# A change to a kernel

A Trainium2 kernel in Tile. Each change is traced through the code before it is run; then its result is given, and at the end why.

## The inputs

From the reference program:

~~~python
D_MODEL = 1024
BATCH = 1
SEQ = 512
DEPTH = 1
DEC_BATCH = 8
DEC_SEQ = 16
PAST_LEN = 128
CHUNK = 64
QBLOCK = 128
ROPE_THETA = 10000.0
LN_EPS = 1e-5
GLA_HEADS = 4
GLA_DK = D_MODEL // 2 // GLA_HEADS
GLA_DV = D_MODEL // GLA_HEADS
GLA_GATE_RANK = 16
GLA_TAU = 16.0
DSA_HEADS = 8
DSA_KV_HEADS = 2
DSA_HEAD_DIM = D_MODEL // DSA_HEADS
IDX_HEADS = 8
IDX_DIM = 64
TOPK_MAX = 256
IDX_W_SCALE = (IDX_HEADS ** -0.5) * (IDX_DIM ** -0.5)
N_GROUPS = 4
EXPERTS_PER_GROUP = 4
N_EXPERTS = N_GROUPS * EXPERTS_PER_GROUP
D_EXPERT = 256
TOP_K_IN_GROUP = 2
ALPHA = (2 * DEPTH) ** 0.25
BETA = (8 * DEPTH) ** -0.25
_SPLIT_SIZES = (GLA_HEADS * GLA_DK, GLA_HEADS * GLA_DK, GLA_HEADS * GLA_DV, GLA_HEADS * GLA_DV, GLA_GATE_RANK,
                DSA_HEADS * DSA_HEAD_DIM, DSA_KV_HEADS * DSA_HEAD_DIM, DSA_KV_HEADS * DSA_HEAD_DIM,
                IDX_HEADS * IDX_DIM, IDX_DIM, IDX_HEADS, D_MODEL, D_MODEL)
D_IN_PROJ = sum(_SPLIT_SIZES)
~~~

The reference program's inputs, by name, type and shape:

~~~text
x_prompt: float32 [1, 512, 1024]
x_sample: float32 [8, 16, 1024]
state_gla: float32 [1, 8, 4, 128, 256]
cache_k: float32 [1, 8, 128, 2, 128]
cache_v: float32 [1, 8, 128, 2, 128]
cache_k_idx: float32 [1, 8, 128, 64]
w_in: float32 [1, 1024, 7256]
w_gla_gate_up: float32 [1, 16, 512]
b_gla_gate: float32 [1, 512]
gla_norm_g: float32 [1, 256]
gla_norm_b: float32 [1, 256]
w_branch_gla: float32 [1, 1024, 1024]
w_branch_dsa: float32 [1, 1024, 1024]
w_out: float32 [1, 1024, 1024]
ln1_g: float32 [1, 1024]
ln1_b: float32 [1, 1024]
w_router_group: float32 [1, 1024, 4]
b_router_group: float32 [1, 4]
w_router_expert: float32 [1, 4, 1024, 4]
b_router_expert: float32 [1, 4, 4]
w_expert_gate: float32 [1, 16, 1024, 256]
w_expert_up: float32 [1, 16, 1024, 256]
w_expert_down: float32 [1, 16, 256, 1024]
ln2_g: float32 [1, 1024]
ln2_b: float32 [1, 1024]
~~~

## The kernel

This version passes the check below. Parts that the changes do not touch are left out, as marked.

~~~python
import math
from contextlib import ExitStack
import numpy as np
import concourse.bass as bass
import concourse.tile as tile
from concourse import mybir
F32 = mybir.dt.float32
F32R = mybir.dt.float32r
I32 = mybir.dt.int32
U32 = mybir.dt.uint32
AF = mybir.ActivationFunctionType
ALU = mybir.AluOpType
AX = mybir.AxisListType
PSUM = bass.MemoryType.PSUM
P = 128
D = 1024
KC = 8
SEQ = 512
NSEQ = 8
TDEC = 16
T = 640
NT = 5
# ... lines 23 to 26 left out
PAST = 128
E = 16
DE = 256
EPS = 1e-5
ALPHA = 2.0 ** 0.25
# ... lines 32 to 36 left out
_UNITS = []
# ... lines 38 to 47 left out
UIDX = {n: i for i, n in enumerate(_UNITS)}
def _rope_tables(dim):
    half = dim // 2
    inv = np.power(np.float32(10000.0), -np.arange(half, dtype=np.float32) / np.float32(half)).astype(np.float32)
    pos = np.concatenate([np.arange(SEQ), np.tile(PAST + np.arange(TDEC), NSEQ)]).astype(np.float32)
    ang = (inv[:, None] * pos[None, :]).astype(np.float32)
    return np.cos(ang).astype(np.float32), np.sin(ang).astype(np.float32)
def _constants():
# ... lines 56 to 72 left out
    c["mask0"] = np.where((j < 64) & (i >= 64), NEG, 0.0)
    c["blk"] = np.where(j // 16 != i // 16, -2e38, 0.0)
    c["dmask"] = (j % 16 == i % 16) * np.float32(IDX_SCALE)
    c["hrep"] = (j == i // 16)
    q = np.arange(4)[None, :, None]
# ... lines 78 to 92 stand in the diff
    w_in = inp["w_in"][0]
    def fm(c):
        return c.reshape(KC, P, P).transpose(1, 0, 2).reshape(P, D)
    def tm(c, half):
        return c[half * 512:(half + 1) * 512].reshape(4, P, 256).transpose(1, 0, 2).reshape(P, D)
# ... lines 98 to 117 left out
    A = {}
# ... lines 119 to 140 left out
        A[g] = np.concatenate([c[n] for n in names], 1)
    return {k: np.ascontiguousarray(v, dtype=np.float32) for k, v in A.items()}
_OUTS = [(T, D), (H, P, DV), (NSEQ, H, P, DV), (P, 2, T), (T, 256), (IDXD, T)]
# ... lines 144 to 151 left out
class Body:
    def __init__(self, tc, A, O, dbg=None, stop=None):
        self.tc, self.nc, self.A, self.O = tc, tc.nc, A, O
        self.dbg = dbg or {}
        self.stop = stop
# ... lines 157 to 162 stand in the diff
        p = self.tc.tile_pool(name=name, bufs=bufs, **kw)
        self.stack.append(p)
        return p.__enter__(), p
    def close(self, p):
        self.stack.remove(p)
        p.__exit__(None, None, None)
    def dump(self, name, ap):
        if name in self.dbg:
            self.nc.sync.dma_start(self.dbg[name], ap)
    def pump(self, n=1):
        for _ in range(n):
# ... lines 174 to 180 left out
        for _ in range(n):
# ... lines 182 to 189 left out
    def consts(self, pool, group):
        names = dict(_CGROUPS)[group]
        c = _constants()
        width = sum(c[n].shape[1] for n in names)
        t = pool.tile([P, width], F32, name=f"c_{group}")
        self.nc.sync.dma_start(t, self.A[group])
        o, r = 0, {}
        for n in names:
            w = c[n].shape[1]
            r[n] = t[:, o:o + w]
            o += w
# ... lines 201 to 221 stand in the diff
        mm = self.nc.tensor.matmul
# ... lines 223 to 225 left out
    def fm(self, name, x, spans):
        hi, lo = self.load_w(name)
        xh, xl = x
        res = []
        for t0, n in spans:
            ps = self.pj.tile([P, 512], F32, tag="pj", name=f"pj_{name}_{t0}")[:, :n]
# ... lines 232 to 236 left out
    def tm(self, name, x):
        w = [self.load_w(name + "a")]
        w.append(self.load_w(name + "b"))
        xh, xl = x
        ps = None
        for t in range(NT):
            if t % 2 == 0:
                ps = self.pj.tile([P, 2, 256], F32, tag="pj", name=f"pj_{name}_{t}")
            o = ps[:, t % 2]
            for k in range(KC):
                hi, lo = w[k // 4]
# ... lines 248 to 253 left out
        self.nc.vector.tensor_tensor(lo, src, hi.bitcast(F32), op=ALU.subtract)
    def rsqrt(self, pool, var, n, tag):
        nc = self.nc
        v = pool.tile([P, n], F32, tag=tag + "v", name=tag + "v")
        y = pool.tile([P, n], F32, tag=tag + "y", name=tag + "y")
        u = pool.tile([P, n], F32, tag=tag + "u", name=tag + "u")
        nc.vector.tensor_scalar(v, var, EPS, None, op0=ALU.add)
        nc.vector.tensor_scalar(y.bitcast(I32), v.bitcast(I32), -0.5, float(0x5F3759DF), op0=ALU.mult, op1=ALU.add)
        for _ in range(3):
            nc.vector.scalar_tensor_tensor(u, y, -0.5, y, op0=ALU.mult, op1=ALU.mult)
            nc.vector.tensor_tensor(u, u, v, op=ALU.mult)
            nc.vector.scalar_tensor_tensor(y, u, 1.5, y, op0=ALU.add, op1=ALU.mult)
        return y
    def run(self):
        self.phases()
        while self.stack:
            self.close(self.stack[-1])
    def phases(self):
# ... lines 272 to 277 stand in the diff
        self.gp0, _gp0 = self.pool("gp0")
# ... lines 279 to 285 stand in the diff
        self.index_proj()
# ... lines 287 to 289 left out
        self.close(_ip)
        self.bg2 = [self.index_select()]
# ... lines 292 to 298 stand in the diff
        self.close(_gp0)
        self.kp, _kp = self.pool("kp", side="left")
# ... lines 301 to 306 left out
        _wp = self.open_w("wp2", "bd7", 2, 2, 1)
        ap, _ap = self.pool("ap")
        while self.bg2:
            self.pump2()
        self.attention(od, ap)
# ... lines 312 to 329 stand in the diff
        self.xh, self.xl = [], []
        for k in range(KC):
            raw = self.ip.tile([P, T], F32, tag="t25", name=f"xr{k}", bufs=9)
            nc.sync.dma_start(raw, self.A["xt"][:, k])
# ... lines 334 to 351 left out
    def small_block(self):
        nc, ip, gp0 = self.nc, self.ip, self.gp0
        self.gr = ip.tile([32, T], F32, name="gr")
# ... lines 355 to 359 left out
        for t0, n, ps in self.fm("small", self.x, [(0, 320), (320, 320)]):
# ... lines 361 to 379 left out
            z = self.at.tile([P, 512], F32, tag="at", name=f"z{t}")
# ... lines 381 to 391 left out
            b = self.at.tile([P, H, P], F32, tag="at", name=f"b{t}")
# ... lines 393 to 399 left out
        C = self.CI
        self.wq = wq = ip.tile([P, 3, IDXH], F32, name="wq")
        wps = self.at.tile([P, 512], F32, tag="at", name="wps")
# ... lines 403 to 408 left out
        wps2 = self.at.tile([P, 512], F32, tag="at", name="wps2")
# ... lines 410 to 422 left out
        self.mask = [self.C["mask0"]] + [self.cp.tile([P, (t + 1) * P], F32, name=f"acc{t}") for t in range(1, 4)]
        self.accs = self.cp.tile([P, 260], F32, name="accs")
    def index_proj(self):
# ... lines 426 to 428 left out
        for u in range(4):
# ... lines 430 to 432 left out
            for i in range(2):
# ... lines 434 to 436 left out
                st = [self.qss[x, :, h * TDEC:(h + 1) * TDEC] for x in (r, o)]
# ... lines 438 to 447 left out
                sc = self.at.tile([P, 512], F32, tag="at", name=f"sc{t}{h}")[:, :n]
# ... lines 449 to 459 left out
        sps = self.at.tile([P, 512], F32, tag="at", name="sps")[:, :256]
        for s in range(NSEQ):
            sc = self.at.tile([P, 512], F32, tag="at", name=f"ss{s}")[:, :256]
# ... lines 463 to 493 left out
    def gla_consts(self):
        nc, gp0 = self.nc, self.gp0
        self.gn = gp0.tile([P, 2, DV], F32, name="gn")
        for i, n in enumerate(("gng", "gnb")):
            a = self.A[n]
            nc.sync.dma_start(self.gn[:, i], bass.AP(tensor=a.tensor, offset=a.offset, ap=[[0, P], [1, DV]]))
        nc.vector.tensor_scalar(self.gn, self.gn, 0.5, None, op0=ALU.mult)
# ... lines 501 to 507 stand in the diff
        self.ogl = [self.op.tile([P, T], F32R, name=f"ogl{i}") for i in range(8)]
# ... lines 509 to 530 left out
        self.m1 = []
# ... lines 532 to 538 left out
        a = gp.tile([P, T], F32, tag="A", name=f"A{h}", bufs=1)
        self.Acur = a
        n8 = T // 8
        d = gp.tile([P, T], F32, tag="E", name=f"d{h}", bufs=2)
# ... lines 543 to 546 left out
        nc.scalar.activation(kk, d, AF.Exp, scale=-1.0)
# ... lines 548 to 552 left out
        pa = self.at.tile([P, 512], F32, tag="at", name=f"pa{h}")
        pb = self.at.tile([P, 512], F32, tag="at", name=f"pb{h}")[:, :P]
# ... lines 555 to 564 left out
            e = gp.tile([P, T], F32, tag="E", name=f"e{h}{s}", bufs=2)[:, :n]
# ... lines 566 to 577 left out
            pa = self.at.tile([P, 512], F32, tag="at", name=f"pa{h}{s}")
# ... lines 579 to 595 left out
                    pb = self.at.tile([P, 512], F32, tag="at", name=f"pb{h}{s}")[:, :P]
# ... lines 597 to 613 left out
        kd = gp.tile([P, T], F32, tag="E", name=f"kd{h}", bufs=2)
# ... lines 615 to 625 left out
        p0 = self.at.tile([P, 512], F32, tag="at", name=f"kp{h}")
        for t in range(4):
            nc.tensor.transpose(p0[:, t * P:(t + 1) * P], kd[:, t * P:(t + 1) * P], self.C["ident"])
        nc.scalar.copy(kt.rearrange("p a b -> p (a b)"), p0)
        p1 = self.at.tile([P, 512], F32, tag="at", name=f"kq{h}")[:, :P]
        nc.tensor.transpose(p1, kd[:, 512:], self.C["ident"])
# ... lines 632 to 635 left out
        mv = gp.tile([P, NT, 2], F32, tag="mv", name=f"mv{h}", bufs=2)
        pos = []
# ... lines 638 to 640 left out
            po = self.at.tile([P, 512], F32, tag="at", name=f"po{h}{t}")[:, :DV]
# ... lines 642 to 646 left out
                    pS = self.at.tile([P, 2, DV], F32, tag="at", name=f"pT{h}{p}")
# ... lines 648 to 663 left out
            st = gp.tile([P, 6], F32, tag="st", name=f"st{h}{t}", bufs=2)
# ... lines 665 to 668 left out
                pS = self.at.tile([P, 512], F32, tag="at", name=f"pS{h}{t}")[:, :DV]
# ... lines 670 to 685 left out
            pt = self.at.tile([P, 2, 2, P], F32, tag="at", name=f"pt{h}{t}")
# ... lines 687 to 692 left out
                    nc.tensor.transpose(pt[:, c, i], o[:, c * P:(c + 1) * P], self.C["ident"])
# ... lines 694 to 705 left out
        for t0, n, ps in self.fm(f"ga{u}", self.x, self.FULL):
# ... lines 707 to 717 left out
        for t0, n, ps in self.fm(f"bg{u}", (self.ogh, self.ogl), self.FULL):
# ... lines 719 to 722 left out
        C = self.C
# ... lines 724 to 735 left out
        for t, ps in self.tm("dv", self.x):
# ... lines 737 to 751 left out
    def attention(self, od, ap):
# ... lines 753 to 755 left out
        rs = ap.tile([P, 512], F32R, name="rs")
# ... lines 757 to 768 left out
    def att_prompt(self, ap, g, t):
# ... lines 770 to 775 left out
        mx = ap.tile([P, 4], F32, tag="mx", name=f"mx{g}{t}", bufs=2)
# ... lines 777 to 779 left out
            ps = self.pj.tile([P, 512], F32, tag="pj", name=f"lg{g}{t}{j}")[:, :n]
# ... lines 781 to 788 left out
        po = self.at.tile([P, 512], F32, tag="at", name=f"pv{g}{t}")
        for kb in range(t + 1):
            pt = self.at.tile([P, 512], F32, tag="at", name=f"ptr{g}{t}{kb}")
            for j in range(4):
                nc.tensor.transpose(pt[:, j * P:(j + 1) * P], pr[j][:, kb * P:(kb + 1) * P], self.C["ident"])
# ... lines 794 to 796 left out
            c = slice(g * P, (g + 1) * P)
            self.mm3(po, self.vdh[:, kb, c], self.vdl[:, kb, c], ph, pl, kb == 0, kb == t)
        pov = po.rearrange("p (j t) -> p j t", j=4)
# ... lines 800 to 807 stand in the diff
        nc.vector.tensor_copy(qs.rearrange("p (s j t) -> p s j t", s=NSEQ, j=4),
                              self.dq[:, 4 * g:4 * g + 4, 512:].rearrange("p j (s t) -> p s j t", t=TDEC))
        mx = ap.tile([P, 4], F32, tag="mx", name=f"mxs{g}", bufs=2)
        sm = ap.tile([P, 4], F32, tag="sm", name=f"sms{g}", bufs=2)
        pr = []
        for b in range(2):
            ps = self.pj.tile([P, 2, 256], F32, tag="pj", name=f"ls{g}{b}")
# ... lines 815 to 826 left out
            for i in range(2):
                p = 2 * b + i
                nc.scalar.activation(q[:, i], ps[:, i], AF.Exp, scale=QK_SCALE, bias=mx[:, p:p + 1],
                                     accum_out=sm[:, p:p + 1])
# ... lines 831 to 834 left out
        po = self.at.tile([P, 512], F32, tag="at", name=f"pvs{g}")
        pn = self.at.tile([P, 512], F32, tag="at", name=f"ptn{g}")
        for p in range(4):
            nc.tensor.transpose(pn[:, p * P:(p + 1) * P], pr[p // 2][:, p % 2, P:], self.C["ident"])
# ... lines 839 to 841 left out
        pp = self.at.tile([P, 512], F32, tag="at", name=f"ptp{g}")
        for p in range(4):
            nc.tensor.transpose(pp[:, p * P:(p + 1) * P], pr[p // 2][:, p % 2, 0:P], self.C["ident"])
# ... lines 845 to 854 left out
    def merge_dsa(self, sp):
# ... lines 856 to 858 left out
        for u in range(8):
            b, m = self.tb[u], self.m1[u]
# ... lines 861 to 866 stand in the diff
                nc.vector.tensor_tensor(m[:, sl], m[:, sl], b[:, sl], op=ALU.add)
# ... lines 868 to 899 stand in the diff
            nc.vector.scalar_tensor_tensor(self.h[t][:, sl], self.h[t][:, sl], ALPHA, ps, op0=ALU.mult, op1=ALU.add)
        for u in range(2):
            for t, ps in self.tm(f"wo{u}", x):
# ... lines 903 to 917 stand in the diff
        self.stack.append(dr)
# ... lines 919 to 941 stand in the diff
        nc.vector.tensor_scalar(self.w4, self.CM["iota"][:, 0:4], -1.0, 4.0, op0=ALU.mult, op1=ALU.add)
# ... lines 943 to 960 stand in the diff
                k = 4 * b + c
                nc.tensor.transpose(pt[:, c], h[:, k * P:(k + 1) * P], self.C["ident"])
            nc.scalar.copy(ht[:, 4 * b:4 * b + 4], pt)
# ... lines 964 to 1014 stand in the diff
        nc.tensor.matmul(pc, self.onesq, self.cum[:, NT], start=True, stop=True)
        w = rp.tile([P, 4, E], F32, name="ovw")
        cnt, nt, base, end = (w[:, i] for i in range(4))
        nc.vector.tensor_copy(cnt, pc)
        nc.vector.tensor_scalar(nt, cnt, 128.5, None, op0=ALU.is_gt)
        for m in range(2, 5):
            nc.vector.scalar_tensor_tensor(nt, cnt, 128.0 * m + 0.5, nt, op0=ALU.is_gt, op1=ALU.add)
        big = rp.tile([P, E, E], F32, name="ovb")
        io = self.CM["iota"]
        nc.vector.tensor_tensor(big, io[:, None, 0:E].to_broadcast([P, E, E]), io[:, 0:E, None].to_broadcast([P, E, E]),
                                op=ALU.is_lt)
        nc.vector.tensor_tensor(big, big, nt[:, None, :].to_broadcast([P, E, E]), op=ALU.mult)
        nc.vector.tensor_reduce(base, big, AX.X, ALU.add)
        nc.vector.tensor_tensor(end, base, nt, op=ALU.add)
        n = NT * 2
        v = rp.tile([P, 3, n], F32, name="ovv")
        pos = self.pos.rearrange("p t i -> p (t i)")
        nc.vector.tensor_tensor(big[:, 0:n], self.oh.rearrange("p t i e -> p (t i) e"),
                                base[:, None, :].to_broadcast([P, n, E]), op=ALU.mult)
        nc.vector.tensor_reduce(v[:, 0], big[:, 0:n], AX.X, ALU.add)
        nc.vector.scalar_tensor_tensor(v[:, 1], v[:, 0], 128.0, pos, op0=ALU.mult, op1=ALU.add)
        nc.vector.tensor_scalar(v[:, 2], pos, 127.5, 1e6, op0=ALU.is_lt, op1=ALU.mult)
        self.ov = rp.tile([P, n], I32, name="ovi")
        nc.vector.scalar_tensor_tensor(self.ov, v[:, 1], -128.0, v[:, 2], op0=ALU.add, op1=ALU.add)
        nc.vector.tensor_tensor(big[:, 0:self.NOV], end[:, None, :].to_broadcast([P, self.NOV, E]),
                                io[:, 0:self.NOV, None].to_broadcast([P, self.NOV, E]), op=ALU.is_le)
        ef = rp.tile([P, self.NOV + 1], F32, name="ef")
        nc.vector.tensor_reduce(ef[:, 0:self.NOV], big[:, 0:self.NOV], AX.X, ALU.add)
        nc.vector.tensor_scalar(ef[:, 0:self.NOV], ef[:, 0:self.NOV], float(E - 1), None, op0=ALU.min)
        nc.vector.tensor_copy(ef[:, self.NOV:], end[:, E - 1:E])
        self.ei = rp.tile([P, self.NOV + 1], I32, name="eix")
        nc.vector.tensor_copy(self.ei, ef)
# ... lines 1047 to 1058 stand in the diff
            self.enext += 1
# ... lines 1060 to 1076 stand in the diff
                k = 4 * b + c
                nc.tensor.transpose(pt[:, c], x[:, k * P:(k + 1) * P], self.C["ident"])
            self.split(xh[:, 4 * b:4 * b + 4], xl[:, 4 * b:4 * b + 4], pt)
        gu = self.pj.tile([P, 512], F32, tag="pj", name="gu")
        for k in range(KC):
# ... lines 1082 to 1095 stand in the diff
            s = slice(n * 512, n * 512 + 512)
# ... lines 1097 to 1103 stand in the diff
            bounds_check=T - 1, oob_is_err=False)
    def scatter(self, y, idx):
        self.nc.gpsimd.indirect_dma_start(
            out=self.yd, out_offset=bass.IndirectOffsetOnAxis(ap=idx, axis=0), in_=y, in_offset=None,
# ... lines 1108 to 1142 stand in the diff
        with tc.If(n > 0):
            nc.sync.dma_start(self.ido.rearrange("(p e) o -> p (e o)", e=self.NOV), self.none[:, 0:self.NOV])
            for c in range(2 * NT):
                nc.gpsimd.indirect_dma_start(
                    out=self.ido, out_offset=bass.IndirectOffsetOnAxis(ap=self.ov[:, c:c + 1], axis=0),
                    in_=self.tok[:, c:c + 1], in_offset=None, bounds_check=self.NOV * P - 1, oob_is_err=False)
            with tc.For_i(0, n, 1) as j:
                e = nc.values_load(self.ei[0:1, bass.ds(j, 1)], engines=[mybir.EngineType.SP], min_val=0, max_val=E - 1)
                idx = self.rp.tile([P, 2], I32, name="oidx")
                nc.sync.dma_start(idx[:, 0:1], self.ido[bass.ds(j * P, P)])
                nc.vector.tensor_scalar(idx[:, 1:2], idx[:, 0:1], 1, None, op0=ALU.logical_shift_right)
# ... lines 1154 to 1160 stand in the diff
    from concourse.bass_utils import run_bass_kernel_spmd
    arrays = prep({k: np.asarray(v) for k, v in inputs.items()})
    nc = bacc.Bacc("TRN2", target_bir_lowering=False, num_devices=1)
    A = {n: nc.dram_tensor(f"in_{n}", a.shape, F32, kind="ExternalInput").ap() for n, a in arrays.items()}
    O = [nc.dram_tensor(f"out_{i}", s, F32, kind="ExternalOutput").ap() for i, s in enumerate(_OUTS)]
# ... lines 1166 to 1169 left out
~~~

## The check

Each version is built for the chip and then run in the instruction-level simulator with its race detector on. The run must end, and the outputs must be finite and agree with the reference within bounds. A version can fail by a data race, a semaphore race, a deadlock, NaN or inf, wrong values, a read of memory that it has not written, or a refusal by the build. The simulator fills memory that was never written with NaN and refuses most reads of bytes that still belong to an earlier tile. Tile gives a tile its slot at its first write; tiles of one tag take their slots in the order in which the code first writes them, while other ready work may be reordered; a deadlock over slots is found when the kernel is built.

## Change 1, to the kernel above

~~~diff
--- before.py
+++ after.py
@@ -78,15 +78,17 @@
     r = np.arange(P)[None, None, :]
     c["rsel"] = (np.arange(P)[:, None, None] == (2 * q + r // 64) * 16 + r % 16).reshape(P, 512)
     c["sut"] = (j < i)
-    c["iota"] = np.broadcast_to(np.arange(32)[None, :], (P, 32))
+    c["iota"] = np.broadcast_to(np.arange(P)[None, :], (P, P))
     c["tokv"] = 256 * (np.arange(10)[None, :] // 2) + np.arange(10)[None, :] % 2 + 2 * j
+    c["tile0"] = np.broadcast_to(P * np.arange(NT)[None, :], (P, NT))
     return {k: np.ascontiguousarray(v, dtype=np.float32) for k, v in c.items()}
 _CGROUPS = [
-    ("ca", ["ident", "cosd", "sind", "mask0", "even", "odd"]),
+    ("c0", ["ident"]),
+    ("ca", ["cosd", "sind", "mask0", "even", "odd"]),
     ("ci", ["cosi", "sini", "blk", "dmask", "hrep"]),
     ("cg", ["up", "us", "m8", "l8", "l16"]),
     ("cr", ["rsel"]),
-    ("cm", ["sut", "iota", "tokv"]),
+    ("cm", ["sut", "iota", "tokv", "tile0"]),
 ]
 def prep(inp):
     x = np.concatenate([inp["x_prompt"].reshape(SEQ, D), inp["x_sample"].reshape(P, D)])
@@ -157,6 +159,7 @@
         self.bg = []
         self.stack = []
         self.wtiles = {}
+        self.wsets = []
         self.wnext = 0
     def pool(self, name, side="right", bufs=1, space=None):
         kw = dict(space=space) if space else dict(side=side, reuse_waits="tile")
@@ -201,21 +204,26 @@
         return r
     def load_w(self, name):
         n = UIDX[name]
-        while self.wnext <= min(n + self.ahead, self.wend):
+        end = next(s[0] for s in self.wsets if n <= s[0])
+        self.ahead_w(min(n + self.ahead, end))
+        return self.wtiles.pop(n)
+    def open_w(self, pool, last, raw, bufs, ahead, side="right"):
+        p, h = self.pool(pool, side)
+        self.ahead = ahead
+        self.wsets.append((UIDX[last], p, raw, bufs))
+        return h
+    def ahead_w(self, n):
+        while self.wnext <= min(n, self.wsets[-1][0]):
             self.wtiles[self.wnext] = self._load_w(self.wnext)
             self.wnext += 1
-        return self.wtiles.pop(n)
-    def open_w(self, pool, last, raw, bufs, ahead):
-        self.wp, h = self.pool(pool)
-        self.wraw, self.wb, self.ahead, self.wend = raw, bufs, ahead, UIDX[last]
-        return h
     def _load_w(self, n):
         nc = self.nc
         name = _UNITS[n]
-        raw = self.wp.tile([P, D], F32, tag="wraw", name=f"wr_{name}", bufs=self.wraw)
+        _, wp, nraw, nw = next(s for s in self.wsets if n <= s[0])
+        raw = wp.tile([P, D], F32, tag="wraw", name=f"wr_{name}", bufs=nraw)
         nc.sync.dma_start(raw, self.A["w"][n])
-        hi = self.wp.tile([P, D], F32R, tag="whi", name=f"wh_{name}", bufs=self.wb)
-        lo = self.wp.tile([P, D], F32R, tag="wlo", name=f"wl_{name}", bufs=self.wb)
+        hi = wp.tile([P, D], F32R, tag="whi", name=f"wh_{name}", bufs=nw)
+        lo = wp.tile([P, D], F32R, tag="wlo", name=f"wl_{name}", bufs=nw)
         self.split(hi, lo, raw)
         return hi, lo
     def mm3(self, out, ah, al, bh, bl, start, stop):
@@ -272,6 +280,7 @@
         tc, nc, A = self.tc, self.nc, self.A
         self.pj, _pj = self.pool("pj", bufs=4, space=PSUM)
         self.at, _at = self.pool("at", bufs=4, space=PSUM)
+        self.c0, _c0 = self.pool("c0", side="left")
         self.cp, _cp = self.pool("cp", side="left")
         _wp = self.open_w("wp", "gb7", 2, 3, 2)
         self.xp, _xp = self.pool("xp")
@@ -279,7 +288,7 @@
         self.ip, _ip = self.pool("ip")
         self.load_x()
         self.CI = self.consts(self.ip, "ci")
-        self.C = self.consts(self.cp, "ca")
+        self.C = {**self.consts(self.c0, "c0"), **self.consts(self.cp, "ca")}
         self.CG = self.consts(self.gp0, "cg")
         self.small_block()
         self.index_init()
@@ -292,7 +301,6 @@
         self.gla()
         self.drain()
         self.close(self._gp)
-        self.hp, _hp = self.pool("hp", side="left")
         self.mp, _mp = self.pool("mp", side="left")
         self.merge_gla()
         self.close(self._op)
@@ -312,18 +320,17 @@
         self.close(_ap)
         self.close(_kp)
         sp, _sp = self.pool("sp", side="left")
+        _wl = self.open_w("wl", "wo3b", 2, 6, 1, side="left")
         self.merge_dsa(sp)
         self.close(_wp)
         self.close(_od)
         self.er, _er = self.pool("er")
         self.rp, _rp = self.pool("rp")
-        _wp = self.open_w("wp3", "wo3b", 2, 6, 4)
         lp, _lp = self.pool("lp")
         self.out_proj(lp)
         self.close(_lp)
-        self.close(_wp)
-        self.close(_sp)
-        self.close(_mp)
+        for p in (_wl, _sp, _mp, self._ma, _cp):
+            self.close(p)
         self.moe()
     def load_x(self):
         nc = self.nc
@@ -501,7 +508,7 @@
         self.qeo = gp0.tile([P, 2, P], F32, name="qeo")
         nc.gpsimd.memset(self.qeo, 0.0)
     def gla(self):
-        self.ma, _ma = self.pool("ma", side="left")
+        self.ma, self._ma = self.pool("ma", side="left")
         self.op, self._op = self.pool("op")
         self.gp, self._gp = self.pool("gp")
         self.ogh = [self.op.tile([P, T], F32R, name=f"ogh{i}") for i in range(8)]
@@ -800,8 +807,8 @@
         self.split(self.odh[:, 4 * g:4 * g + 4, sl], self.odl[:, 4 * g:4 * g + 4, sl], pov)
     def att_sample(self, ap, g, rs):
         nc = self.nc
-        pk = self.hp.tile([P, NSEQ, P], F32, tag="hx", name=f"pk{g}", bufs=NT)
-        pv = self.hp.tile([P, NSEQ, P], F32, tag="hx", name=f"pv{g}", bufs=NT)
+        pk = ap.tile([P, NSEQ, P], F32, tag="pk", name=f"pk{g}", bufs=2)
+        pv = ap.tile([P, NSEQ, P], F32, tag="pk", name=f"pv{g}", bufs=2)
         nc.sync.dma_start(pk, self.A["pk"][g])
         nc.sync.dma_start(pv, self.A["pv"][g])
         qs = ap.tile([P, 512], F32, tag="qh", name=f"qs{g}", bufs=1)
@@ -861,6 +868,8 @@
             pools = ((sp, 2), (sp, 2)) if u == 0 else ((self.mp, 12), (self.ma, 4) if u < 5 else (self.mp, 12))
             self.mh.append(pools[0][0].tile([P, T], F32R, tag="mm", name=f"mh{u}", bufs=pools[0][1]))
             self.ml.append(pools[1][0].tile([P, T], F32R, tag="mm", name=f"ml{u}", bufs=pools[1][1]))
+            if u == 7:
+                self.ahead = 4
             for t0, n, ps in self.fm(f"bd{u}", x, self.FULL):
                 sl = slice(t0, t0 + n)
                 nc.vector.scalar_tensor_tensor(b[:, sl], b[:, sl], 1.0, ps, op0=ALU.add, op1=ALU.mult)
@@ -868,32 +877,35 @@
                 nc.scalar.activation(self.mh[u][:, sl], m[:, sl], AF.Copy, scale=0.5)
                 nc.vector.scalar_tensor_tensor(self.ml[u][:, sl], m[:, sl], 0.5, self.mh[u][:, sl].bitcast(F32),
                                                op0=ALU.mult, op1=ALU.subtract)
+            if u >= 2:
+                self.ahead_w(UIDX["bd7"] + (u - 1))
     def bcast(self, tile_, src, n):
         self.nc.sync.dma_start(tile_, bass.AP(tensor=src.tensor, offset=src.offset, ap=[[0, P], [1, n]]))
-    def layer_norm(self, pool, r, g, b, tag):
-        nc = self.nc
-        st = pool.tile([P, 2, 6], F32, tag=tag + "st", name=tag + "st", bufs=2)
-        mv = pool.tile([P, 3], F32, tag=tag + "mv", name=tag + "mv", bufs=2)
-        for i in range(2):
-            nc.vector.bn_stats(st[:, i], r[:, i * 512:(i + 1) * 512])
-        nc.vector.bn_aggr(mv[:, 0:2], st)
-        rs = self.rsqrt(pool, mv[:, 1:2], 1, tag)
-        nc.vector.scalar_tensor_tensor(mv[:, 2:3], mv[:, 0:1], -1.0, rs, op0=ALU.mult, op1=ALU.mult)
-        nc.scalar.activation(r, r, AF.Identity, scale=rs, bias=mv[:, 2:3])
-        nc.vector.tensor_tensor(r, r, g, op=ALU.mult)
-        nc.vector.tensor_tensor(r, r, b, op=ALU.add)
+    def norm_stats(self, pool, r, tag, n=1):
+        nc = self.nc
+        st = pool.tile([P, n, 2, 6], F32, tag=tag + "st", name=tag + "st", bufs=2)
+        mv = pool.tile([P, n, 2], F32, tag=tag + "mv", name=tag + "mv", bufs=2)
+        for j in range(n):
+            for i in range(2):
+                nc.vector.bn_stats(st[:, j, i], r[j][:, i * 512:(i + 1) * 512])
+            nc.vector.bn_aggr(mv[:, j], st[:, j])
+        rs = self.rsqrt(pool, mv[:, :, 1], n, tag)
+        mr = pool.tile([P, n], F32, tag=tag + "mr", name=tag + "mr", bufs=2)
+        nc.vector.scalar_tensor_tensor(mr, mv[:, :, 0], -1.0, rs, op0=ALU.mult, op1=ALU.mult)
+        return rs, mr
     def out_proj(self, lp):
         nc = self.nc
-        self.CM = self.consts(self.hp, "cm")
+        self.CM = self.consts(self.rp, "cm")
+        self.h = []
+        for t in range(NT):
+            x = self.er.tile([P, D], F32, name=f"h{t}")
+            nc.sync.dma_start(x, self.A["x"][t * P:(t + 1) * P])
+            self.h.append(x)
         ln1 = lp.tile([P, 2, D], F32, name="ln1")
         self.bcast(ln1[:, 0], self.A["ln1g"], D)
         self.bcast(ln1[:, 1], self.A["ln1b"], D)
-        self.h = []
-        for t in range(NT):
-            x = self.hp.tile([P, D], F32, tag="hx", name=f"h{t}", bufs=NT)
-            nc.sync.dma_start(x, self.A["x"][t * P:(t + 1) * P])
-            self.h.append(x)
         self.moe_init()
+        self.prefetch(self.NR1)
         x = (self.mh, self.ml)
         def res(t, u, ps):
             sl = slice(u * 256, (u + 1) * 256)
@@ -903,15 +915,25 @@
                 res(t, u, ps)
         last = [self.tm("wo2", x), self.tm("wo3", x)]
         for t in range(NT):
+            h = self.h[t]
             for u in range(2):
                 _, ps = next(last[u])
                 res(t, 2 + u, ps)
-            self.layer_norm(self.rp, self.h[t], ln1[:, 0], ln1[:, 1], "l1")
-            self.dump(f"h{t}", self.h[t])
-            self.route(t)
+            rs, mr = self.norm_stats(self.rp, [h], "l1")
+            nc.scalar.activation(h, h, AF.Identity, scale=rs, bias=mr)
+            nc.vector.tensor_tensor(h, h, ln1[:, 0], op=ALU.mult)
+            nc.vector.tensor_tensor(h, h, ln1[:, 1], op=ALU.add)
+            self.dump(f"h{t}", h)
+            self.logits(lp, t)
+            if t == 2:
+                self.route(0, 3)
+        self.route(3, 2)
     NOV = 9
     NONE = 4096
-    NRAW = 8
+    NR1 = 8
+    NR2 = 7
+    NLAST = 2
+    NEW = 8
     def moe_init(self):
         nc, tc, rp = self.nc, self.tc, self.rp
         dr = tc.tile_pool(name="dr", bufs=1, space=bass.MemoryType.DRAM)
@@ -919,23 +941,25 @@
         dr = dr.__enter__()
         self.hd = dr.tile([T, D], F32, name="hd")
         self.yd = dr.tile([2 * T, D], F32, name="yd")
-        self.ids = dr.tile([E * P, 1], I32, name="ids")
         self.ido = dr.tile([self.NOV * P, 1], I32, name="ido")
         none = rp.tile([P, E], I32, name="none")
         nc.vector.memset(none, self.NONE)
         self.none = none
-        nc.sync.dma_start(self.ids.rearrange("(p e) o -> p (e o)", e=E), none)
         self.wr = rp.tile([P, KC, 20], F32, name="wr")
         nc.sync.dma_start(self.wr, self.A["wr"])
         self.br = rp.tile([P, 20], F32, name="br")
         self.bcast(self.br, self.A["br"], 20)
+        self.lg = rp.tile([P, NT, 20], F32, name="lg")
         self.oh = rp.tile([P, NT, 2, E], F32, name="oh")
         self.cum = rp.tile([P, NT + 1, E], F32, name="cum")
         nc.vector.memset(self.cum[:, 0], 0.0)
         self.gate = rp.tile([P, NT, 2], F32, name="gate")
         self.pos = rp.tile([P, NT, 2], F32, name="pos")
+        self.place = rp.tile([P, NT * 2, P], F32, name="place")
         self.tok = rp.tile([P, NT * 2], I32, name="tok")
         nc.vector.tensor_copy(self.tok, self.CM["tokv"])
+        self.idn = rp.tile([P, NT * 2], F32, name="idn")
+        nc.vector.tensor_scalar(self.idn, self.CM["tokv"], float(self.NONE), None, op0=ALU.subtract)
         self.onesq = rp.tile([P, P], F32, name="onesq")
         nc.vector.memset(self.onesq, 1.0)
         self.w4 = rp.tile([P, 4], F32, name="w4")
@@ -943,18 +967,14 @@
         self.xb = [self.er.tile([P, D], F32, name=f"xb{i}") for i in range(2)]
         for x in self.xb:
             nc.gpsimd.memset(x, 0.0)
-        self.eraw, self.enext = {}, 0
-    def first_max(self, v, mx, oh, tmp):
-        nc = self.nc
-        nc.vector.tensor_reduce(mx, v, AX.X, ALU.max)
-        nc.vector.scalar_tensor_tensor(tmp[:, 0:4], v, mx, self.w4, op0=ALU.is_equal, op1=ALU.mult)
-        nc.vector.tensor_reduce(tmp[:, 4:5], tmp[:, 0:4], AX.X, ALU.max)
-        nc.vector.tensor_scalar(oh, self.w4, tmp[:, 4:5], None, op0=ALU.is_equal)
-    def route(self, t):
-        nc, rp = self.nc, self.rp
+        for i in range(2 * NT):
+            nc.sync.dma_start(self.yd[i * P:(i + 1) * P], self.xb[i % 2])
+        self.eraw, self.enext, self.nraw = {}, 0, 0
+    def logits(self, lp, t):
+        nc = self.nc
         h = self.h[t]
         nc.sync.dma_start(self.hd[t * P:(t + 1) * P], h)
-        ht = rp.tile([P, KC, P], F32, tag="ht", name=f"ht{t}", bufs=1)
+        ht = lp.tile([P, KC, P], F32, tag="ht", name=f"ht{t}", bufs=2)
         for b in range(2):
             pt = self.at.tile([P, 4, P], F32, tag="at", name=f"hp{t}{b}")
             for c in range(4):
@@ -964,51 +984,92 @@
         ps = self.at.tile([P, 512], F32, tag="at", name=f"lr{t}")[:, :20]
         for k in range(KC):
             nc.tensor.matmul(ps, ht[:, k], self.wr[:, k], start=k == 0, stop=k == KC - 1)
-        lg = rp.tile([P, 20], F32, tag="lg", name=f"lg{t}", bufs=2)
-        nc.vector.tensor_tensor(lg, ps, self.br, op=ALU.add)
-        w = rp.tile([P, 48], F32, tag="rw", name=f"rw{t}", bufs=2)
-        og, o1, o2, el, ex = w[:, 0:4], w[:, 4:8], w[:, 8:12], w[:, 12:16], w[:, 16:20]
-        gmx, m1, m2, se = w[:, 20:21], w[:, 21:22], w[:, 22:23], w[:, 23:24]
-        tmp, tm16 = w[:, 24:29], w[:, 32:48]
-        g = lg[:, 0:4]
-        self.first_max(g, gmx, og, tmp)
-        t16 = tm16.rearrange("p (g e) -> p g e", e=4)
-        nc.vector.tensor_tensor(t16, lg[:, 4:20].rearrange("p (g e) -> p g e", e=4),
-                                og[:, :, None].to_broadcast([P, 4, 4]), op=ALU.mult)
-        nc.vector.tensor_reduce(el, t16.rearrange("p g e -> p e g"), AX.X, ALU.add)
-        self.first_max(el, m1, o1, tmp)
+        nc.vector.tensor_tensor(self.lg[:, t], ps, self.br, op=ALU.add)
+    def first_max(self, v, mx, oh, tmp, n):
+        nc = self.nc
+        w4 = self.w4[:, None, :].to_broadcast([P, n, 4])
+        nc.vector.tensor_reduce(mx, v, AX.X, ALU.max)
+        nc.vector.tensor_tensor(tmp, v, mx[:, :, None].to_broadcast([P, n, 4]), op=ALU.is_equal)
+        nc.vector.tensor_tensor(tmp, tmp, w4, op=ALU.mult)
+        m = self.rp.tile([P, n], F32, tag="fm", name="fm", bufs=2)
+        nc.vector.tensor_reduce(m, tmp, AX.X, ALU.max)
+        nc.vector.tensor_tensor(oh, w4, m[:, :, None].to_broadcast([P, n, 4]), op=ALU.is_equal)
+    def route(self, t0, n):
+        nc, rp = self.nc, self.rp
+        ts = slice(t0, t0 + n)
+        lg = self.lg[:, ts]
+        w4 = rp.tile([P, 6, n, 4], F32, name=f"rw{t0}")
+        og, o1, o2, el, tmp, ex = (w4[:, i] for i in range(6))
+        w1 = rp.tile([P, 4, n], F32, name=f"rs{t0}")
+        gmx, m1, m2, se = (w1[:, i] for i in range(4))
+        w16 = rp.tile([P, n, 4, 4], F32, name=f"rx{t0}")
+        g = lg[:, :, 0:4]
+        self.first_max(g, gmx, og, tmp, n)
+        nc.vector.tensor_tensor(w16, lg[:, :, 4:20].rearrange("p n (g e) -> p n g e", e=4),
+                                og[:, :, :, None].to_broadcast([P, n, 4, 4]), op=ALU.mult)
+        nc.vector.tensor_reduce(el, w16.rearrange("p n g e -> p n e g"), AX.X, ALU.add)
+        self.first_max(el, m1, o1, tmp, n)
         nc.vector.scalar_tensor_tensor(el, o1, -3e38, el, op0=ALU.mult, op1=ALU.add)
-        self.first_max(el, m2, o2, tmp)
-        oh = self.oh[:, t]
+        self.first_max(el, m2, o2, tmp, n)
+        oh = self.oh[:, ts]
         for i, o in enumerate((o1, o2)):
-            nc.vector.tensor_tensor(oh[:, i].rearrange("p (g e) -> p g e", e=4), og[:, :, None].to_broadcast([P, 4, 4]),
-                                    o[:, None, :].to_broadcast([P, 4, 4]), op=ALU.mult)
-        both = rp.tile([P, E], F32, tag="both", name=f"both{t}", bufs=2)
-        nc.vector.tensor_tensor(both, oh[:, 0], oh[:, 1], op=ALU.add)
-        nc.vector.tensor_tensor(self.cum[:, t + 1], self.cum[:, t], both, op=ALU.add)
-        pp = self.at.tile([P, 512], F32, tag="at", name=f"pp{t}")[:, :E]
-        nc.tensor.matmul(pp, self.CM["sut"], both, start=True, stop=t == 0)
-        if t:
-            nc.tensor.matmul(pp, self.onesq, self.cum[:, t], start=False, stop=True)
-        pv = rp.tile([P, 2, E], F32, tag="pv", name=f"pv{t}", bufs=2)
-        ei = rp.tile([P, 2], F32, tag="ei", name=f"ei{t}", bufs=2)
-        nc.vector.tensor_tensor(pv, oh, self.CM["iota"][:, None, 0:E].to_broadcast([P, 2, E]), op=ALU.mult)
-        nc.vector.tensor_reduce(ei, pv, AX.X, ALU.add)
-        nc.vector.tensor_tensor(pv, oh, pp[:, None, :].to_broadcast([P, 2, E]), op=ALU.mult)
-        nc.vector.tensor_reduce(self.pos[:, t], pv, AX.X, ALU.add)
-        slot = rp.tile([P, 2], I32, tag="slot", name=f"slot{t}", bufs=2)
-        nc.vector.scalar_tensor_tensor(slot, self.pos[:, t], float(E), ei, op0=ALU.mult, op1=ALU.add)
+            nc.vector.tensor_tensor(oh[:, :, i].rearrange("p n (g e) -> p n g e", e=4),
+                                    og[:, :, :, None].to_broadcast([P, n, 4, 4]),
+                                    o[:, :, None, :].to_broadcast([P, n, 4, 4]), op=ALU.mult)
+        both = rp.tile([P, n, E], F32, name=f"both{t0}")
+        nc.vector.tensor_tensor(both, oh[:, :, 0], oh[:, :, 1], op=ALU.add)
+        for i in range(n):
+            nc.vector.tensor_tensor(self.cum[:, t0 + i + 1], self.cum[:, t0 + i], both[:, i], op=ALU.add)
+        pp = self.at.tile([P, 512], F32, tag="at", name=f"pp{t0}")[:, :n * E]
+        nc.tensor.matmul(pp, self.CM["sut"], both.rearrange("p n e -> p (n e)"), start=True, stop=False)
+        nc.tensor.matmul(pp, self.onesq, self.cum[:, ts].rearrange("p n e -> p (n e)"), start=False, stop=True)
+        ids = rp.tile([P, n, 2, E], F32, name=f"ids{t0}")
+        nc.vector.tensor_tensor(ids, oh, self.idn[:, 2 * t0:2 * (t0 + n)].rearrange("p (n i) -> p n i", i=2)[
+            :, :, :, None].to_broadcast([P, n, 2, E]), op=ALU.mult)
+        pv = rp.tile([P, n, 2, E], F32, name=f"pv{t0}")
+        ppv = pp.rearrange("p (n e) -> p n e", e=E)
         for i in range(2):
-            nc.gpsimd.indirect_dma_start(
-                out=self.ids, out_offset=bass.IndirectOffsetOnAxis(ap=slot[:, i:i + 1], axis=0),
-                in_=self.tok[:, 2 * t + i:2 * t + i + 1], in_offset=None, bounds_check=E * P - 1, oob_is_err=False)
-        nc.vector.tensor_scalar(ex, g, gmx, None, op0=ALU.subtract)
-        nc.scalar.activation(ex, ex, AF.Exp, accum_out=se)
+            nc.vector.tensor_tensor(pv[:, :, i], oh[:, :, i], ppv, op=ALU.mult)
+        nc.vector.tensor_reduce(self.pos[:, ts], pv, AX.X, ALU.add)
+        j0, m = 2 * t0, 2 * n
+        nc.vector.tensor_tensor(self.place[:, j0:j0 + m], self.CM["iota"][:, None, :].to_broadcast([P, m, P]),
+                                self.pos[:, ts].rearrange("p t i -> p (t i)")[:, :, None].to_broadcast([P, m, P]),
+                                op=ALU.is_equal)
+        if t0 == 0:
+            self.lps = self.pj.tile([P, 512], F32, tag="pj", name="lps")[:, 0:E]
+        for j in range(m):
+            nc.tensor.matmul(self.lps, self.place[:, j0 + j], ids.rearrange("p t i e -> p (t i) e")[:, j],
+                             start=j0 + j == 0, stop=j0 + j == 2 * NT - 1)
+        nc.vector.tensor_tensor(ex, g, gmx[:, :, None].to_broadcast([P, n, 4]), op=ALU.subtract)
+        nc.scalar.activation(ex, ex, AF.Exp)
+        nc.vector.tensor_reduce(se, ex, AX.X, ALU.add)
         nc.vector.tensor_tensor(m2, m2, m1, op=ALU.subtract)
         nc.scalar.activation(m2, m2, AF.Exp)
-        nc.vector.tensor_scalar(m1, m2, 1.0, se, op0=ALU.add, op1=ALU.mult)
-        nc.vector.reciprocal(self.gate[:, t, 0:1], m1)
-        nc.vector.tensor_tensor(self.gate[:, t, 1:2], self.gate[:, t, 0:1], m2, op=ALU.mult)
+        nc.vector.scalar_tensor_tensor(m1, m2, 1.0, se, op0=ALU.add, op1=ALU.mult)
+        gt = self.gate[:, ts]
+        nc.vector.reciprocal(gt[:, :, 0], m1)
+        nc.vector.tensor_tensor(gt[:, :, 1], gt[:, :, 0], m2, op=ALU.mult)
+    def last_experts(self):
+        nc, rp = self.nc, self.rp
+        k = self.NLAST
+        n = 2 * NT
+        gr = rp.tile([P, n, k], F32, name="lgr")
+        nc.vector.tensor_tensor(gr, self.oh.rearrange("p t i e -> p (t i) e")[:, :, E - k:],
+                                self.gate.rearrange("p t i -> p (t i)")[:, :, None].to_broadcast([P, n, k]), op=ALU.mult)
+        ps = self.at.tile([P, 512], F32, tag="at", name="lgs")[:, 0:k]
+        for j in range(n):
+            nc.tensor.matmul(ps, self.place[:, j], gr[:, j], start=j == 0, stop=j == n - 1)
+        self.gs = rp.tile([P, k], F32, name="gs")
+        nc.vector.tensor_copy(self.gs, ps)
+        tk = rp.tile([P, k], F32, name="tk")
+        nc.vector.tensor_copy(tk, self.lst[:, 1, E - k:])
+        tr = rp.tile([P, k, NT], F32, name="tr")
+        nc.vector.tensor_tensor(tr, tk[:, :, None].to_broadcast([P, k, NT]),
+                                self.CM["tile0"][:, None, :].to_broadcast([P, k, NT]), op=ALU.subtract)
+        self.rows = self.ep.tile([P, k, NT, P], F32R, name="rows")
+        for i in range(k):
+            nc.vector.tensor_tensor(self.rows[:, i], self.CM["iota"][:, None, :].to_broadcast([P, NT, P]),
+                                    tr[:, i, :, None].to_broadcast([P, NT, P]), op=ALU.is_equal)
     def overflow_rows(self):
         nc, rp = self.nc, self.rp
         pc = self.at.tile([P, 512], F32, tag="at", name="pcnt")[:, :E]
@@ -1047,12 +1108,18 @@
     def fetch_expert(self, e, i):
         src = self.A["wgu"] if i < 4 else self.A["wdn"]
         s = src[e] if isinstance(e, int) else src[bass.ds(e, 1)].rearrange("o p k c -> (o p) k c")
-        raw = self.er.tile([P, D], F32, tag="eraw", name=f"er{i}", bufs=self.NRAW)
+        raw = self.raw_tile(f"er{i}")
         if i < 4:
             self.nc.sync.dma_start(raw.rearrange("p (k c) -> p k c", k=2), s[:, 2 * i:2 * i + 2])
         else:
             self.nc.sync.dma_start(raw, s[:, i - 4])
         return raw
+    def raw_tile(self, name):
+        n = self.nraw % (self.NR1 + self.NR2)
+        self.nraw += 1
+        if n < self.NR1:
+            return self.er.tile([P, D], F32, tag="eraw", name=name, bufs=self.NR1)
+        return self.ep.tile([P, D], F32, tag="eraw2", name=name, bufs=self.NR2)
     def prefetch(self, n):
         while self.enext < min(n, 6 * E):
             self.eraw[self.enext] = self.fetch_expert(self.enext // 6, self.enext % 6)
@@ -1060,17 +1127,17 @@
     def split_expert(self, raws):
         w = []
         for i, raw in enumerate(raws):
-            hi = self.ep.tile([P, D], F32R, tag="ehi", name=f"eh{i}", bufs=9)
-            lo = self.ep.tile([P, D], F32R, tag="elo", name=f"el{i}", bufs=9)
+            hi = self.ep.tile([P, D], F32R, tag="ehi", name=f"eh{i}", bufs=self.NEW)
+            lo = self.ep.tile([P, D], F32R, tag="elo", name=f"el{i}", bufs=self.NEW)
             self.nc.scalar.copy(hi, raw)
             eng = self.nc.gpsimd if i in (2, 5) else self.nc.vector
             eng.tensor_tensor(lo, raw, hi.bitcast(F32), op=ALU.subtract)
             w.append((hi, lo))
         return w
-    def expert(self, x, w, y):
+    def expert(self, x, w, put):
         nc, wp = self.nc, self.ep
-        xh = wp.tile([P, KC, P], F32R, tag="xh", name="exh", bufs=2)
-        xl = wp.tile([P, KC, P], F32R, tag="xl", name="exl", bufs=2)
+        xh = wp.tile([P, KC, P], F32R, tag="xh", name="exh", bufs=1)
+        xl = wp.tile([P, KC, P], F32R, tag="xl", name="exl", bufs=1)
         for b in range(2):
             pt = self.at.tile([P, 4, P], F32, tag="at", name=f"xt{b}")
             for c in range(4):
@@ -1082,14 +1149,14 @@
             hi, lo = w[k // 2]
             c = slice(k % 2 * 512, k % 2 * 512 + 512)
             self.mm3(gu, xh[:, k], xl[:, k], hi[:, c], lo[:, c], k == 0, k == KC - 1)
-        hd = wp.tile([P, DE], F32, tag="hd", name="hd", bufs=2)
+        hd = wp.tile([P, DE], F32, tag="hd", name="hd", bufs=1)
         nc.scalar.activation(hd, gu[:, 0:DE], AF.Silu)
         nc.vector.tensor_tensor(hd, hd, gu[:, DE:], op=ALU.mult)
         pt = self.at.tile([P, 4, P], F32, tag="at", name="hdt")[:, 0:2]
         for c in range(2):
             nc.tensor.transpose(pt[:, c], hd[:, c * P:(c + 1) * P], self.C["ident"])
-        hh = wp.tile([P, 2, P], F32R, tag="hh", name="hh", bufs=2)
-        hl = wp.tile([P, 2, P], F32R, tag="hl", name="hl", bufs=2)
+        hh = wp.tile([P, 2, P], F32R, tag="hh", name="hh", bufs=1)
+        hl = wp.tile([P, 2, P], F32R, tag="hl", name="hl", bufs=1)
         self.split(hh, hl, pt)
         for n in range(2):
             ps = self.pj.tile([P, 512], F32, tag="pj", name=f"y{n}")
@@ -1097,7 +1164,7 @@
             for c in range(2):
                 hi, lo = w[4 + c]
                 self.mm3(ps, hh[:, c], hl[:, c], hi[:, s], lo[:, s], c == 0, c == 1)
-            nc.scalar.copy(y[:, s], ps)
+            put(s, ps)
     def gather(self, x, idx):
         self.nc.gpsimd.indirect_dma_start(
             out=x, out_offset=None, in_=self.hd, in_offset=bass.IndirectOffsetOnAxis(ap=idx, axis=0),
@@ -1108,35 +1175,71 @@
             bounds_check=2 * T - 1, oob_is_err=False)
     def moe(self):
         nc, rp = self.nc, self.rp
-        self.ep, _ep = self.pool("ep")
-        lst = rp.tile([P, 2, E], I32, name="lst")
-        nc.sync.dma_start(lst[:, 0], self.ids.rearrange("(p e) o -> p (e o)", e=E))
+        self.ep, _ep = self.pool("ep", side="left")
+        self.prefetch(self.NR1 + self.NR2)
+        self.lst = lst = rp.tile([P, 2, E], I32, name="lst")
+        nc.vector.tensor_scalar(lst[:, 0], self.lps, float(self.NONE), None, op0=ALU.add)
         nc.vector.tensor_scalar(lst[:, 1], lst[:, 0], 1, None, op0=ALU.logical_shift_right)
-        self.overflow_rows()
-        ln2 = rp.tile([P, 2, D], F32, name="ln2")
-        self.bcast(ln2[:, 0], self.A["ln2g"], D)
-        self.bcast(ln2[:, 1], self.A["ln2b"], D)
         self.gather(self.xb[0], lst[:, 1, 0:1])
+        self.ln2 = self.ep.tile([P, 2, D], F32, name="ln2")
+        self.bcast(self.ln2[:, 0], self.A["ln2g"], D)
+        self.bcast(self.ln2[:, 1], self.A["ln2b"], D)
+        last = []
         for e in range(E):
             if e + 1 < E:
                 self.gather(self.xb[(e + 1) % 2], lst[:, 1, e + 1:e + 2])
-            self.prefetch(6 * e + 6 + self.NRAW)
             w = self.split_expert([self.eraw.pop(6 * e + i) for i in range(6)])
-            y = self.ep.tile([P, D], F32, tag="ey", name=f"ey{e}", bufs=2)
-            self.expert(self.xb[e % 2], w, y)
-            self.scatter(y, lst[:, 0, e:e + 1])
+            self.prefetch(6 * e + 6 + self.NR1 + self.NR2)
+            if e < E - self.NLAST:
+                y = self.ep.tile([P, D], F32, tag="ey", name=f"ey{e}", bufs=2)
+                self.expert(self.xb[e % 2], w, lambda s, ps: nc.scalar.copy(y[:, s], ps))
+                self.scatter(y, lst[:, 0, e:e + 1])
+            else:
+                i = e - (E - self.NLAST)
+                yh = self.ep.tile([P, D], F32R, tag="ey", name=f"eyh{e}", bufs=2)
+                yl = self.ep.tile([P, D], F32R, tag="eyl", name=f"eyl{e}", bufs=self.NLAST)
+                g = self.gs[:, i:i + 1]
+                def put(s, ps):
+                    nc.scalar.activation(yh[:, s], ps, AF.Copy, scale=g)
+                    nc.vector.scalar_tensor_tensor(yl[:, s], ps, g, yh[:, s].bitcast(F32), op0=ALU.mult,
+                                                   op1=ALU.subtract)
+                self.expert(self.xb[e % 2], w, put)
+                last.append((yh, yl))
+            if e == 0:
+                self.last_experts()
+                self.overflow_rows()
+                for t in range(NT):
+                    nc.gpsimd.tensor_scalar(self.h[t], self.h[t], ALPHA, None, op0=ALU.mult)
+            if e == E - self.NLAST - 1:
+                self.overflow()
+                self.combine()
         for t in range(NT):
-            nc.vector.tensor_scalar(self.h[t], self.h[t], ALPHA, None, op0=ALU.mult)
-        self.overflow()
+            self.finish(t, last)
+    def combine(self):
+        nc = self.nc
         for t in range(NT):
             h = self.h[t]
             src = self.yd[2 * t * P:2 * (t + 1) * P].rearrange("(p i) c -> p i c", i=2)
             for i in range(2):
-                y = self.er.tile([P, D], F32, tag="eraw", name=f"yf{t}{i}", bufs=self.NRAW)
+                y = self.raw_tile(f"yf{t}{i}")
                 nc.sync.dma_start(y, src[:, i])
                 nc.vector.scalar_tensor_tensor(h, y, self.gate[:, t, i:i + 1], h, op0=ALU.mult, op1=ALU.add)
-            self.layer_norm(rp, h, ln2[:, 0], ln2[:, 1], "l2")
-            nc.sync.dma_start(self.O[0][t * P:(t + 1) * P], h)
+    def finish(self, t, last):
+        nc, h = self.nc, self.h[t]
+        n = 2 * len(last)
+        for c in range(2):
+            s = slice(c * 512, c * 512 + 512)
+            ps = self.pj.tile([P, 512], F32, tag="pj", name=f"yt{t}{c}")
+            for i, y in enumerate(last):
+                for j in range(2):
+                    nc.tensor.matmul(ps, self.rows[:, i, t], y[j][:, s], start=i + j == 0, stop=2 * i + j == n - 1)
+            nc.vector.tensor_tensor(h[:, s], h[:, s], ps, op=ALU.add)
+        rs, mr = self.norm_stats(self.rp, [h], "l2")
+        nc.scalar.activation(h, h, AF.Identity, scale=rs, bias=mr)
+        for c, eng in ((slice(0, 640), nc.vector), (slice(640, D), nc.gpsimd)):
+            eng.tensor_tensor(h[:, c], h[:, c], self.ln2[:, 0, c], op=ALU.mult)
+            eng.tensor_tensor(h[:, c], h[:, c], self.ln2[:, 1, c], op=ALU.add)
+        nc.sync.dma_start(self.O[0][t * P:(t + 1) * P], h)
     def overflow(self):
         nc, tc = self.nc, self.tc
         n = nc.values_load(self.ei[0:1, self.NOV:self.NOV + 1], min_val=0, max_val=self.NOV)
@@ -1154,7 +1257,7 @@
                 self.gather(self.xb[0], idx[:, 1:2])
                 w = self.split_expert([self.fetch_expert(e, i) for i in range(6)])
                 y = self.ep.tile([P, D], F32, tag="ey", name="eyo", bufs=2)
-                self.expert(self.xb[0], w, y)
+                self.expert(self.xb[0], w, lambda s, ps: nc.scalar.copy(y[:, s], ps))
                 self.scatter(y, idx[:, 0:1])
 def kernel(**inputs):
     import concourse.bacc as bacc
~~~

### Trace

**Step 1. The hunks.**
- Constants: `iota` is widened to 128 columns, `tile0` is added, `ident` moves to group `c0`.
- `wsets`, `load_w`, `open_w`, `ahead_w`: weight units past `bd7` may be loaded early, into pool `wl` (tags `wraw` 2, `whi`/`wlo` 6).
- `phases`: `hp` is gone; `c0` and `wl` are left-side pools; the closes are reordered.
- `att_sample`: `pk`/`pv` move to `ap`, tag `pk`, 2 bufs.
- `merge_dsa`: calls `ahead_w` from u=2.
- `norm_stats`, `out_proj`: `h{t}` lives in `er`; routing runs in batches (0,3) and (3,2).
- `moe_init`: adds `place`, `idn`, `lg`; zeroes `yd`.
- `route`: the DRAM id list becomes PSUM tile `lps` (tag `pj`).
- `last_experts`, `finish`: experts 14 and 15 are combined by matmul.
- `fetch_expert`/`raw_tile`: raws rotate over `eraw` (8) and `eraw2` (7); `ehi`/`elo` have 8 bufs.
- `moe`: `overflow()` and `combine()` run after expert 13, inside the expert loop.

**Step 2. Constants and pools.** The old readers of `iota` use 0:4, 0:E and 0:NOV, all inside 128. The left closes are `_wl, _sp, _mp, self._ma, _cp`, the reverse of the opening order cp, ma, mp, sp, wl; `c0` stays below them, so `self.C["ident"]` survives for the experts. Whether an omitted line still names `hp` cannot be seen. The space total cannot be formed.

**Step 3. Does `ahead_w` at u=2 block itself?** `wp2` has 2 `whi` slots and ahead 1. After `load_w` for bd2, `wnext` is bd4. The call then traces bd4, bd5, bd6, bd7 and the next unit. bd4 takes bd2's slot; bd5 needs bd3's, released by the matmuls of bd3, which come later in the code. Those matmuls need only bd3's own `whi`/`wlo`, written earlier, and `pj` slots. They need nothing from bd5, so bd5's write merely waits. At u=7 the limit is bd7+6, six units in six slots. The seventh is first asked for at the second `wo` pair, after the first pair's matmuls have been traced. No cycle.

**Step 4. `lps` among the `pj` slots.** First writes run: wo2 t0, wo3 t0, wo2 t2, wo3 t2, `lps`, wo2 t4, wo3 t4. When `lps` comes, the two t0 tiles have finished their readers for t=0 and 1. Before t=4, the t2 tiles are read at t=2 and 3. Four slots suffice. `lps` is read by `nc.vector.tensor_scalar(lst[:, 0], self.lps, ...)` before `gu` of later experts needs its slot. Its group starts at `j0 + j == 0` and stops at 9. The Trainium skill's PSUM page confines a first matmul's clear to its own bank and quadrants, and two live PSUM tiles never share a bank, so groups in between leave the partial sum alone.

**Step 5. Are the routing values right?** For batch (0,3), `pp` is [128, 48]: `sut` times `both`, then `onesq` times `cum[:, 0:3]`, where `cum[0]` is memset. For (3,2) it uses `cum[:, 3:5]`, written by the adds of i=2 in the first batch and i=0 in the second. `ids` holds token − 4096 at the chosen expert; adding 4096 gives the token, or 4096 for an empty position. Positions of 128 or more match no `iota` entry and are left to overflow. The id products are integers below 2^24, multiplied by 0 or 1. Operands have at most three free dimensions, and each elementwise op has at most one PSUM input.

**Step 6. The last two experts.** `place` maps `gr` to `gs`. `rows` is 1 where the row equals `tk − 128t`; an empty id gives 2048, which exceeds every row of the five tiles. `yd` is zeroed by ten DMAs from the memset `xb`, so rows of experts 14 and 15 that are not overflow read zero in `combine`. `yh` and `yl` are written before `finish` reads them. `eyo` takes an `ey` slot before expert 14 and frees it after its scatter. The values close.

**Step 7. Which raws are live when `overflow()` is called?** The loop does `split_expert(...)` for e and then `self.prefetch(6 * e + 6 + self.NR1 + self.NR2)`, capped at 96. By hand:
- e=0: units 0–5 are split, prefetch reaches 21; live 6–20, fifteen tiles in fifteen slots.
- e=12: prefetch reaches 93.
- e=13: units 78–83 are split, prefetch reaches min(99, 96) = 96; live 84–95, twelve tiles.

No other caller of `raw_tile` has run, so `nraw` is 96. Modulo 15, units 84–89 are 9–14, all `eraw2`; units 90–95 are 0–5, all `eraw`. Thus six of the seven `eraw2` slots and six of the eight `eraw` slots hold data whose only reader is the split of experts 14 and 15, later in the code.

**Step 8. What does overflow ask for?** At e=13, `if e == E - self.NLAST - 1: self.overflow()`. Its body has `w = self.split_expert([self.fetch_expert(e, i) for i in range(6)])`. The counters are 96 to 101, modulo 15 giving 6, 7, 8, 9, 10, 11. Two go to `eraw`, which has two free slots. Four go to `eraw2`, which has one: the slot of unit 83, split at e=13. `er2` takes it. `er3` needs a slot from among units 84–89.

**Step 9. Could expert 14's split run first and free it, as bd3 did in step 3?** That split starts with `nc.scalar.copy(hi, raw)` into tag `ehi` and writes `lo` into `elo`. Overflow's own `split_expert` writes six tiles of the same tags earlier in the code. First writes within one tag keep code order, so expert 14's `eh0` follows overflow's `eh5`, which is copied from `er5`, which in turn comes after `er3` in `eraw2`. The chain is: `er3` waits for a slot of units 84–89; any such slot is freed by expert 14's split; that split waits for overflow's `eh5`; `eh5` waits for `er5`, behind `er3`. It closes on itself. Overflow's body also sits inside `tc.If`, a discrete unit into which the outside split cannot be interleaved. A zero run-time count does not help, because slots are assigned when the kernel is built.

**Step 10. Remaining places.** `combine` asks for counters 102 on, also before expert 14 in the code, but expert 14 needs nothing from `combine` before its split; that alone would only wait. `finish` has each `pj` tile read before the rotation returns. The DRAM id list was removed with its scatters and its reader together, so no orphaned read remains in the printed lines.

**Step 11. Weighing.** The routing and the final combination hold up on the printed lines. The slot cycle in steps 7–9 does not depend on data or timing: twelve live raws plus six new ones exceed fifteen slots, and four into one free `eraw2` slot fails first. The forecast is a deadlock over slots, reported when the kernel is built. An unseen space shortage is the main alternative.

Verdict before the run: it deadlocks (chance of passing: 5 in 100).

### Result

The version deadlocked.

~~~text
DeadlockException: Deadlock detected!
Tile er2_9904 (needed by I-9840, BassTileConditionalBlock from kernel.py::1246) is waiting for a slot of tag 'eraw2' of pool 'ep' (bufs=7); only 6 of that tag's slots are held (by er0_9535, er1_9537, er2_9539, er3_9639, er4_9641, er5_9643), but this control-flow block can't start until as many are free as its body uses.
If the tiles on a line above must be live at the same time, raise bufs= for their tag or give some of them another tag.
  line 1269, in kernel: with tile.TileContext(nc) as tc:
~~~

## Trying a fix

Steps 7 to 9 found this: `er2` is the third of four `eraw2` requests by the block, and six of its `bufs=7` slots are held. Prefetch must stop at 93 before `overflow()`. Separately, `overflow` regathers `self.xb[0]`, already loaded for expert 14; `self.xb[1]` is free there.

~~~diff
--- before.py
+++ after.py
@@ -1190,5 +1190,6 @@
                 self.gather(self.xb[(e + 1) % 2], lst[:, 1, e + 1:e + 2])
             w = self.split_expert([self.eraw.pop(6 * e + i) for i in range(6)])
-            self.prefetch(6 * e + 6 + self.NR1 + self.NR2)
+            if e != E - self.NLAST - 1:
+                self.prefetch(6 * e + 6 + self.NR1 + self.NR2)
             if e < E - self.NLAST:
                 y = self.ep.tile([P, D], F32, tag="ey", name=f"ey{e}", bufs=2)
@@ -1214,4 +1215,5 @@
                 self.overflow()
                 self.combine()
+                self.prefetch(6 * E)
         for t in range(NT):
             self.finish(t, last)
@@ -1255,8 +1257,8 @@
                 nc.sync.dma_start(idx[:, 0:1], self.ido[bass.ds(j * P, P)])
                 nc.vector.tensor_scalar(idx[:, 1:2], idx[:, 0:1], 1, None, op0=ALU.logical_shift_right)
-                self.gather(self.xb[0], idx[:, 1:2])
+                self.gather(self.xb[1], idx[:, 1:2])
                 w = self.split_expert([self.fetch_expert(e, i) for i in range(6)])
                 y = self.ep.tile([P, D], F32, tag="ey", name="eyo", bufs=2)
-                self.expert(self.xb[0], w, lambda s, ps: nc.scalar.copy(y[:, s], ps))
+                self.expert(self.xb[1], w, lambda s, ps: nc.scalar.copy(y[:, s], ps))
                 self.scatter(y, idx[:, 0:1])
 def kernel(**inputs):
~~~

At the block, units 84 to 92 hold six `eraw2` and three `eraw` slots. Counters 93 to 98 ask for one and five, which fills both tags exactly. `combine` passes its `eraw2` loads through the one remaining slot, then units 93 to 95 go to `eraw`. Expert 14 keeps its rows in `self.xb[0]`. The exact fit is tight, and a later fault in the build is the remaining risk. Chance of passing: 77 in 100.

The patched version passed the check.

The run confirms that the build and the simulated check pass; the patched version was not run on a chip. The cause has one slip: "`er2` is the third of four `eraw2` requests" is false, since counters 98 to 101 make it the first. The patch cures the slot fault. It gives up the early loads of units 93 to 95. The `self.xb[1]` hunk was not tested alone, so it is not proven.

## Why change 1 failed

The rule is in the message, for this block and its `eraw2` tiles: this control-flow block can't start until as many of that tag's slots are free as its body uses. Before the change `self.overflow()` stood after the loop, when every expert raw had been popped and split.

The second rule concerns data: a buffer that the loop has filled for its next trip may not be refilled before that trip reads it. The same move into the loop broke it for expert 14's rows.

On a chip. The build stops while the instructions are being ordered, so no program exists and nothing reaches a chip.

The trace in hindsight. Steps 7 to 9 decided it, and their live sets and residues recount correctly.

Step 8, "`er2` takes it. `er3` needs a slot", is false: the message names `er2_9904`, because the block needs all four `eraw2` slots free before it starts. Step 9 begins its chain at `er3` by the same slip; the cycle holds with `er2` in its place.

Step 5, "adding 4096 gives the token", is false: `tokv` is twice the token plus the choice, which is a row of `yd`, and only `lst[:, 1]`, shifted right by one, is the token. The code uses both rightly.

Step 6, "The values close", is false. At e=13 the loop has already traced the gather of expert 14's rows into `xb[(e + 1) % 2]`, which is `xb[0]`. Overflow then gathers into `xb[0]` before expert 14 reads it, so any overflow tile would spoil expert 14. The failing version never ran, so no run showed this. The patched version gathers into `self.xb[1]`, which expert 13 has read and which is filled for expert 15 only at e=14.

Steps 2 and 3 rested partly on left-out lines. The first build stop did not settle the values; the patched version passed with the same pools and slot counts.

To carry over. When a conditional body is moved into a loop that prefetches ahead, count at that point the slots per tag that live prefetched tiles hold against as many as the body uses in all, and check which shared buffers the loop has already filled for its next trip.
